# A change to a kernel

A Trainium2 kernel in raw Bass. Each change is traced through the code before it is run; then its result is given, and at the end why.

## The inputs

From the reference program:

~~~python
D_MODEL = 1024
BATCH = 1
SEQ = 1024
DEPTH = 2
DEC_BATCH = 1
DEC_SEQ = 32
PAST_LEN = 512
CHUNK = 64
QBLOCK = 128
N_A = DEPTH // 2
N_B = DEPTH - N_A
H_A = 8
DK_A = D_MODEL // (2 * H_A)
DV_A = D_MODEL // H_A
QK_A = H_A * DK_A
V_A = H_A * DV_A
IN_A = 2 * QK_A + 2 * V_A + 2 * H_A
H_B = 8
HD_B = D_MODEL // (2 * H_B)
K_B = H_B * 2 * HD_B
V_B = H_B * 2 * HD_B
Q_B = H_B * 2 * HD_B
D_FF = 4 * D_MODEL
EPS = 1e-6
NEG_INF = -1e30
kernel_name = 'yoco_mlstm_diffattn_stream_step'
_drawn_inputs = setup_inputs
def setup_inputs(seed: int = 0) -> dict:
    key = jax.random.key(seed)
    ks = jax.random.split(key, 32)
    def nrm(k, shape, scale):
        return jax.random.normal(k, shape, jnp.float32) * scale
    return {
        'x_prompt': nrm(ks[0], (BATCH, SEQ, D_MODEL), 1.0),
        'x_sample': nrm(ks[1], (DEC_BATCH, DEC_SEQ, D_MODEL), 1.0),
        'cache_k': nrm(ks[2], (DEC_BATCH, PAST_LEN, H_B, 2, HD_B), 1.0),
        'cache_v': nrm(ks[3], (DEC_BATCH, PAST_LEN, H_B, 2 * HD_B), 1.0),
        'state_c': nrm(ks[4], (N_A, DEC_BATCH, H_A, DK_A, DV_A), 0.5),
        'state_n': nrm(ks[5], (N_A, DEC_BATCH, H_A, DK_A), 0.5),
        'state_m': nrm(ks[6], (N_A, DEC_BATCH, H_A), 1.0),
        'w_in_a': nrm(ks[7], (N_A, D_MODEL, IN_A), D_MODEL ** -0.5),
        'b_i_a': nrm(ks[8], (N_A, H_A), 0.1),
        'b_f_a': 3.0 + nrm(ks[9], (N_A, H_A), 0.5),
        'g_h_a': 1.0 + nrm(ks[10], (N_A, V_A), 0.02),
        'w_out_a': nrm(ks[11], (N_A, V_A, D_MODEL), V_A ** -0.5),
        'g_kv': 1.0 + nrm(ks[12], (D_MODEL,), 0.02),
        'w_kv': nrm(ks[13], (D_MODEL, K_B + V_B), D_MODEL ** -0.5),
        'w_q_b': nrm(ks[14], (N_B, D_MODEL, Q_B), D_MODEL ** -0.5),
        'lambda_q1': nrm(ks[15], (N_B, HD_B), 0.1),
        'lambda_k1': nrm(ks[16], (N_B, HD_B), 0.1),
        'lambda_q2': nrm(ks[17], (N_B, HD_B), 0.1),
        'lambda_k2': nrm(ks[18], (N_B, HD_B), 0.1),
        'g_sub_b': 1.0 + nrm(ks[19], (N_B, V_B), 0.02),
        'w_o_b': nrm(ks[20], (N_B, V_B, D_MODEL), V_B ** -0.5),
        'g_mix_pre': 1.0 + nrm(ks[21], (DEPTH, D_MODEL), 0.02),
        'g_mix_post': 1.0 + nrm(ks[22], (DEPTH, D_MODEL), 0.02),
        'g_ffn_pre': 1.0 + nrm(ks[23], (DEPTH, D_MODEL), 0.02),
        'g_ffn_post': 1.0 + nrm(ks[24], (DEPTH, D_MODEL), 0.02),
        'w_up': nrm(ks[25], (DEPTH, D_MODEL, D_FF), D_MODEL ** -0.5),
        'w_down': nrm(ks[26], (DEPTH, D_FF, D_MODEL), D_FF ** -0.5),
    }
def setup_inputs(seed=0):
    import zlib
    import numpy as np
    out = dict(_drawn_inputs(seed))
    spreads = {}
    factors = {'g_h_a': 3.607,
     'g_kv': 2.857,
     'lambda_k2': 3.9,
     'g_sub_b': 5.544,
     'g_mix_post': 2.903,
     'g_ffn_pre': 3.21,
     'g_ffn_post': 3.373}
    for name, (base, spread) in spreads.items():
        noise = np.random.default_rng([zlib.crc32(name.encode()), seed]).standard_normal(out[name].shape)
        drawn = base * np.exp(spread * noise) if base else spread * noise
        out[name] = __import__('jax').numpy.asarray(drawn.astype(out[name].dtype))
    for name, factor in factors.items():
        out[name] = (out[name] * factor).astype(out[name].dtype)
    return out
~~~

## The kernel

This version passes the check below. Parts that the changes do not touch are left out, as marked.

~~~python
from contextlib import ExitStack
import math
import concourse.bass as bass
from concourse import mybir
F32 = mybir.dt.float32
F32R = mybir.dt.float32r
ALU = mybir.AluOpType
ACT = mybir.ActivationFunctionType
AX = mybir.AxisListType.X
P = 128
D = 1024
KB = D // P
SEQ, DEC = 1024, 32
T = SEQ + DEC
NG = 3
G = T // NG
PAST = 512
H = 8
DK, DV = 64, 128
LC = 128
NT = SEQ // P
NCH = NT + 1
NPAIR = H // 2
# ... lines 24 to 50 left out
def stream_step(nc, x_prompt, x_sample, cache_k, cache_v, state_c, state_n, state_m, w_in, b_i, b_f, g_h, w_out,
# ... lines 52 to 54 left out
    with ExitStack() as ctx:
        def sb(name, shape, dt=F32, scope=ctx):
            return scope.enter_context(nc.sbuf_tensor(name, shape, dt))
        sems = {}
        def sem(name):
            if name not in sems:
                sems[name] = ctx.enter_context(nc.semaphore(name))
            return sems[name]
        X = sb("X", [P, KB, T])
        XH = sb("XH", [P, KB, T], F32R)
        XL = sb("XL", [P, KB, T], F32R)
        WR = sb("WR", [P, 2, D])
        WH = sb("WH", [P, 2, D], F32R)
        WL = sb("WL", [P, 2, D], F32R)
        RB = sb("RB", [P, T])
        STG = sb("STG", [P, 2, T])
        SQ = sb("SQ", [P, T])
        TV = sb("TV", [P, 3, NCH])
        ident = sb("ident", [P, P])
# ... lines 74 to 80 left out
        with ExitStack() as sc:
            VR = sb("VR", [P, 13, P], F32, sc)
            CK = sb("CK", [P, 4, P], F32, sc)
# ... lines 84 to 86 left out
            QL = sb("QL", [P, 2, T], F32R, sc)
            VH = sb("VH", [P, 13, P], F32R, sc)
# ... lines 89 to 91 left out
            TH = sb("TH", [P, 2, KB, P], F32R, sc)
            TL = sb("TL", [P, 2, KB, P], F32R, sc)
# ... lines 94 to 111 left out
        with ExitStack() as sc:
            WG = sb("WG", [P, KB, 16], F32, sc)
            WGH = sb("WGH", [P, KB, 40], F32R, sc)
            WGL = sb("WGL", [P, KB, 40], F32R, sc)
            RST = sb("RST", [H, T], F32, sc)
            gain_rows = sb("gain_rows", [len(GAINS) * KB, P], F32, sc)
            lam_in = sb("lam_in", [P, 4, DK], F32, sc)
            XT = sb("XT", [P, 4, D], F32, sc)
        with ExitStack() as sc:
            CH = sb("CH", [P, 2, 16, LC], F32, sc)
            RC = sb("RC", [H, 2, LC], F32, sc)
            KN = sb("KN", [P, 4 * P], F32, sc)
            VC = sb("VC", [P, H, DV + 1], F32, sc)
# ... lines 125 to 132 stand in the diff
            mask = sb("mask", [P, LC], F32, sc)
        SN = SQ[:, 0:H * DV].rearrange("p (h e) -> p h e", h=H)
        with ExitStack() as sc:
            OG = sb("OG", [P, 4, T], F32, sc)
        PS = ctx.enter_context(nc.psum_tensor("PS", [P, 8, 512], F32))
# ... lines 138 to 140 left out
        def grp(g):
            return slice(g * G, (g + 1) * G)
# ... lines 143 to 155 left out
        class Chunk:
            def __init__(self, i, m):
                self.n, self.par, self.half = 2 * i + m, m % 2, i + m // 2
                self.sample = isinstance(i, int) and self.n == NT
                self.L = DEC if self.sample else LC
                self.f = slice(0, self.L)
                self.cols = slice(SEQ, T) if self.sample else bass.ds(self.n * LC, LC)
# ... lines 163 to 168 stand in the diff
            def __init__(self, q, m):
                self.hp, self.i = (m % TPT) // (NT + 1), m % (NT + 1)
                self.n = TPT * q + m
                self.h = 2 * q + m // (NT + 1)
                self.par, self.slot = m % 2, m % 6
# ... lines 174 to 179 left out
                self.f = slice(0, self.L)
# ... lines 181 to 187 left out
            def turned(self, T4):
                out = []
                for b in range(0, len(self.blocks), 4):
                    w = min(4, len(self.blocks) - b)
                    if self.sample and b == 4:
                        out.append((PS[0:DEC, 5, 0:self.L], T4[0:DEC, self.par, 4, self.f]))
                    else:
                        out.append((PS[:, 4 + b // 4, 0:w * self.L].rearrange("p (t q) -> p t q", t=w),
                                    T4[:, self.par, b:b + w, self.f]))
                return out
            def number(self, c, w=1):
                return AS[self.f, self.slot, c:c + w]
# ... lines 200 to 210 left out
        def _(sp):
# ... lines 212 to 226 left out
            for j, v in enumerate([lq1, lk1, lq2, lk2]):
                sp.dma_start(lam_in[:, j, :], v.to_broadcast([P, DK])).then_inc(consts, 16)
# ... lines 229 to 264 left out
        def _(pe):
# ... lines 266 to 270 left out
            def unit(s, w_count, g0):
                pe.wait_ge(w_lo, w_count)
                for g in range(NG):
                    bank = PS[:, 3 * s + g, 0:G]
                    pe.wait_ge(bank_free, g0 + (g + 1))
                    for k in range(KB):
                        ws = slice(k * P, k * P + P)
                        mm = three(bank, WH[:, s, ws], WL[:, s, ws], XH[:, k, grp(g)], XL[:, k, grp(g)],
                                   k == 0, k == KB - 1)
                    mm.then_inc(mm_done, 1)
# ... lines 281 to 284 left out
            def first_pair(u0, g0, split, n=2):
                pe.wait_ge(w_lo, u0 + n)
                pe.wait_ge(bank_free, g0 + RING)
                for k in range(KB):
                    pe.wait_ge(sem("x_lo"), KB * SPLITS[split] + k + 1)
                    ws = slice(k * P, k * P + P)
                    for s in range(n):
                        for g in range(NG):
                            mm = three(PS[:, 3 * s + g, 0:G], WH[:, s, ws], WL[:, s, ws], XH[:, k, grp(g)],
                                       XL[:, k, grp(g)], k == 0, k == KB - 1)
                            if k == KB - 1:
                                mm.then_inc(mm_done, 1)
            def token_sums(name):
                pe.wait_ge(sem("sq_sum"), SUMS[name])
                for t in range(NCH):
                    L = P if t < NT else DEC
                    mm = pe.matmul(PS[0:L, 7, t:t + 1], SQ[:, t * P:t * P + L], ones[:, :], start=True, stop=True)
                mm.then_inc(sem("tok_sum"), 1)
            def spread_rms(name):
                n = NORMS[name]
                pe.wait_ge(sem("tok_pow"), n + 1)
                for t in range(NCH):
                    L = P if t < NT else DEC
                    if t == NT:
                        pe.wait_ge(sem("rb"), 3 * n + 1)
                    mm = pe.matmul(PS[:, 6 + t // 4 % 2, (t % 4) * P:(t % 4) * P + L],
                                   TV[0:L, 2, t:t + 1].to_broadcast([L, P]), ident[0:L, 0:L], start=True, stop=True)
                    if t % 4 == 3 or t == NT:
                        mm.then_inc(sem("tok_spread"), 1)
            barrier(pe, PH["load"])
            pe.wait_ge(sem("gains_in"), 16 * 7)
            pe.wait_ge(sem("ident"), 2)
            pe.transpose(PS[:, 7, 0:88], gain_rows[:, :], ident[0:88, 0:88]).then_inc(sem("gains_turned"), 1)
            with pe.Fori(0, NT // 4) as i:
                for j in range(4):
# ... lines 320 to 322 left out
                    for b in range(KB):
                        mm = pe.transpose(PS[:, 2 * (j % 2) + b // 4, (b % 4) * P:(b % 4) * P + P],
                                          XT[:, j, b * P:b * P + P], ident[:, :])
                    mm.then_inc(sem("x_turned"), 1)
# ... lines 327 to 329 left out
            for b in range(KB):
                mm = pe.transpose(PS[:, b // 4, (b % 4) * DEC:(b % 4 + 1) * DEC], XT[0:DEC, 0, b * P:b * P + P], ident[0:DEC, 0:DEC])
            mm.then_inc(sem("x_turned"), 1)
            pe.wait_ge(sem("wg_lo"), 1)
            for g in range(NG):
                pe.wait_ge(sem("x_lo0"), -(-(g + 1) * G // P))
                for k in range(KB):
                    mm = three(PS[0:40, 5 - g, 0:G], WGH[:, k, :], WGL[:, k, :], XH[:, k, grp(g)], XL[:, k, grp(g)],
                               k == 0, k == KB - 1)
                mm.then_inc(sem("gates_mm"), 1)
# ... lines 340 to 342 left out
            unit(1, 2, 3)
            dense(U_PROJ, G_PROJ, 16)
            unit(0, FILL0, 3 * (FILL0 - 1))
# ... lines 346 to 362 stand in the diff
                                   CH[r, C.par, h // 2, C.f], start=True, stop=True)
                mm.then_inc(sem("c_scores"), 1)
            def numerator(C):
                pe.wait_ge(sem("c_vc"), C.n + 1)
                pe.wait_ge(sem("c_vc2"), C.n + 1)
                pe.wait_ge(sem("c_cols"), C.n + 1)
                pe.wait_ge(sem("c_qi"), C.n + 1)
# ... lines 370 to 399 stand in the diff
                for h in range(H):
                    mm = pe.transpose(PS[:, 5 + h // 4, (h % 4) * C.L:(h % 4 + 1) * C.L], HN[C.f, h, :], ident[C.f, C.f])
                mm.then_inc(sem("c_hT"), 1)
            def fill(C, g):
                s = (C.par + 1) % 2
                pe.wait_ge(w_lo, C.n + (FILL0 + 1))
                pe.wait_ge(bank_free, 3 * C.n + (RING + 3 * FILL0 + g))
                for k in range(KB):
                    ws = slice(k * P, k * P + P)
                    mm = three(PS[:, 7, 0:G], WH[:, s, ws], WL[:, s, ws], XH[:, k, grp(g)], XL[:, k, grp(g)],
                               k == 0, k == KB - 1)
                mm.then_inc(mm_done, 1)
# ... lines 412 to 423 left out
            pe.sem_inc(sem("c_hT"), 1)
# ... lines 425 to 432 left out
            pe.wait_ge(sem("cs_in"), 64)
# ... lines 434 to 438 left out
            def boundary(name, u0, g0):
# ... lines 440 to 447 left out
            def mlp(l, u0, g0):
                def group(j, first=False):
                    for m in range(3 if first else 0, 4):
                        unit(m % 2, 8 * j + (u0 + m + 1), 36 * j + (g0 + 3 * m))
                    for d in range(4):
                        s = d % 2
                        pe.wait_ge(w_lo, 8 * j + (u0 + 5 + d))
                        for b in range(2):
                            for g in range(NG):
                                pe.wait_ge(bank_free, 36 * j + (g0 + 12 + 6 * d + 3 * b + g + 1))
                                for k in range(4):
# ... lines 459 to 461 left out
                                    mm = three(PS[:, 3 * b + g, 0:G], WH[:, s, ws], WL[:, s, ws],
                                               HH[:, k, grp(g)], HL[:, k, grp(g)], k == 0, k == 3)
                                mm.then_inc(mm_done, 1)
# ... lines 465 to 470 left out
            def rows_of(s, v3):
                pe.wait_ge(bank_free, RING + G_KV + 3 + v3)
                pe.wait_ge(sem("kv_rows"), v3)
                for t in range(NT):
                    mm = pe.transpose(PS[:, 6 + t // 4, (t % 4) * P:(t % 4) * P + P], STG[:, s, t * P:t * P + P],
                                      ident[:, :])
                    if t % 4 == 3:
                        mm.then_inc(sem("kv_turned"), 1)
                pe.wait_ge(sem("kv_rows"), v3 + 1)
                pe.transpose(PS[0:DEC, 6, 0:P], STG[:, s, SEQ:T], ident[:, :]).then_inc(sem("kv_turned"), 1)
# ... lines 481 to 487 left out
            def att_scores(t, first):
                for m in range(2):
# ... lines 490 to 499 left out
                    if t.sample:
                        if m == 0:
                            pe.wait_ge(sem("kc_lo"), t.h + 1)
                        pe.sem_inc(sem("sample_step"), 1)
                    for c in range(0, t.keys, 512):
# ... lines 505 to 509 left out
                        if not t.sample and c + w == t.keys:
                            pe.matmul(PS[t.f, t.bank(m, c), w - P:w], MA[r, :], MB[r, :], start=False, stop=False,
                                      skip_group_check=True)
                        pe.matmul(out, QH[r, t.hp, qs], kl, start=False, stop=False)
                        mm = pe.matmul(out, QL[r, t.hp, qs], kh, start=False, stop=True)
                    mm.then_inc(sem("a_scores"), 1)
            def att_turn(t):
                pe.wait_ge(sem("a_tlo"), t.n)
                pe.wait_ge(sem("a_comb"), t.n + 1)
                if t.sample:
                    pe.sem_inc(sem("sample_step"), 1)
                for b, K in t.blocks:
                    mm = pe.transpose(PS[0:K, 4 + b // 4, (b % 4) * t.L:(b % 4 + 1) * t.L],
                                      P0[t.f, t.par, b * P:b * P + K], ident[t.f, t.f])
                mm.then_inc(sem("a_turned"), 1)
            def att_values(t, first):
# ... lines 526 to 532 left out
                if t.sample:
                    pe.wait_ge(sem("vc_lo"), t.h + 1)
                    pe.sem_inc(sem("sample_step"), 1)
                for b, K in t.blocks:
                    k = slice(0, K)
                    mm = three(PS[t.f, 6, 0:P], TH[k, t.par, b, t.f], TL[k, t.par, b, t.f], VH[k, t.v0 + b, :],
                               VL[k, t.v0 + b, :], b == 0, b == len(t.blocks) - 1)
                mm.then_inc(sem("a_out"), 1)
            def att_out(t, end):
                pe.wait_ge(sem("a_oc"), t.n + (1 if end else 2))
                pe.wait_ge(sem("a_on"), t.n + 1)
                if t.sample:
                    pe.sem_inc(sem("sample_step"), 1)
                pe.transpose(PS[:, 6, P:P + t.L], ON[t.f, t.par, :], ident[t.f, t.f]).then_inc(sem("a_oT"), 1)
            def att_fill(q, t):
# ... lines 548 to 555 left out
                for k in range((i0 % 24) // 3, (i0 % 24) // 3 + 4):
                    ws = slice(k * P, k * P + P)
                    mm = three(PS[:, 7, 0:G], WH[:, s, ws], WL[:, s, ws], XH[:, k, grp(g)], XL[:, k, grp(g)],
                               k == 0, k == KB - 1)
                if i0 % 24 == 12:
                    mm.then_inc(mm_done, 1)
            def att_cache(q, t):
                pe.wait_ge(sem("ck_in"), 32 * q + (16 * t.hp + 16))
                pe.wait_ge(bank_free, 6 * q + (RING + G_Q + 3 * (t.hp + 1)))
                for b in range(4):
                    mm = pe.transpose(PS[:, 7, b * P:b * P + P], CK[:, b, :], ident[:, :])
                mm.then_inc(sem("a_ckT"), 1)
# ... lines 568 to 596 left out
            for t in range(NCH):
                L = P if t < NT else DEC
# ... lines 599 to 601 left out
                for b in range(KB):
                    mm = pe.transpose(PS[0:L, 2 * (t % 4) + b // 4, (b % 4) * P:(b % 4) * P + P],
                                      X[:, b, t * P:t * P + L], ident[:, :])
                mm.then_inc(sem("y_turned"), 1)
        @block.scalar
        def _(act):
            mm_done, bank_free, w_hi = sem("mm_done"), sem("bank_free"), sem("w_hi")
            def split_hi(s, u2, g):
# ... lines 610 to 612 left out
                act.activation(WH[:, s, :], WR[:, s, :], ACT.Copy).then_inc(w_hi, 1)
            def square(src, s, g):
                act.activation(STG[:, s, grp(g)], src, ACT.Square).then_inc(sem("squared"), 1)
            def take_rms(name):
                n = NORMS[name]
                for b, c in enumerate((slice(0, 512), slice(512, SEQ), slice(SEQ, T))):
                    act.wait_ge(sem("tok_spread"), 3 * n + b + 1)
                    act.activation(RB[:, c], PS[:, 6 + b % 2, 0:c.stop - c.start], ACT.Copy).then_inc(sem("rb"), 1)
            act.sem_inc(sem("x_cp_a"), 2)
            barrier(act, PH["load"])
            act.wait_ge(sem("gains_turned"), 1)
            act.activation(GN[:, :], PS[:, 7, 0:88], ACT.Copy).then_inc(sem("gains"), 1)
            def weights_hi():
# ... lines 626 to 628 left out
                act.activation(WGH[:, :, 0:8], WG[:, :, 0:8], ACT.Copy).then_inc(sem("wg_hi"), 1)
                act.activation(WGH[:, :, 32:40], WG[:, :, 8:16], ACT.Copy).then_inc(sem("wg_hi"), 1)
            def tile(t):
                return (slice(t * P, t * P + P), P) if t < NT else (slice(SEQ, T), DEC)
            def x_tile(t):
# ... lines 634 to 640 left out
                act.activation(X[:, 0:4, c], PS[:, 2 * (t % 2), 0:4 * L].rearrange("p (b t) -> p b t", b=4), ACT.Copy)\
                    .then_inc(sem("x_cp_a"), 1)
            def x_hi(t):
                c, L = tile(t)
                act.wait_ge(sem("x_scaled"), t + 1)
                act.activation(XH[:, :, c], XG[:, t % 2, :, 0:L], ACT.Copy).then_inc(sem("x_hi0"), 1)
# ... lines 647 to 676 left out
            act.dma_start(gate_s.rearrange("r h t -> h r t"), rows[0:H, 0:2, :]).then_inc(sem("gate_st"), 16)
            act.dma_start(m_prompt[0].rearrange("b h -> h b"), rows[0:H, R_M, SEQ - 1:SEQ]).then_inc(sem("m_st"), 16)
            act.dma_start(m_sample[0].rearrange("b h -> h b"), rows[0:H, R_M, T - 1:T]).then_inc(sem("m_st"), 16)
            act.wait_ge(sem("cs_zero"), 1)
# ... lines 681 to 689 stand in the diff
                    stored_unit(i, s, 6 * i + 3 * s, proj_s[2 * i + s])
            def load_qkv(C):
                act.dma_start(CH[:, C.par, :, C.f], proj_s[0:16, :, C.cols].rearrange("b p t -> p b t"))\
                    .then_inc(sem(f"ch_in{C.par}"), 16)
            def load_exponents(C):
                act.dma_start(DT[:, :, C.f], gate_s[0][:, C.cols].unsqueeze(0).to_broadcast([P, H, C.L]))\
                    .then_inc(sem("dt_in"), 16)
            def load_inter(C):
                for a in range(2):
                    act.dma_start(QI[64 * a:64 * a + 64, :, C.f],
                                  gate_s[1].rearrange("(p a) t -> a p t", a=2)[a][:, C.cols].unsqueeze(0)
                                  .to_broadcast([64, NPAIR, C.L])).then_inc(sem("qi_in"), 16)
            def load_rows(C):
                act.dma_start(RC[:, :, C.f], rows[0:H, 2:4, C.cols]).then_inc(sem("rc_in"), 16)
# ... lines 704 to 712 left out
            def chunk_in(C):
                act.wait_ge(sem("c_turned"), C.n + 1)
                act.activation(KN[C.f, :], PS[C.f, 6, :], ACT.Copy, scale=K_SCALE).then_inc(sem("c_kn"), 1)
                act.activation(VC[C.f, 0:4, 0:DV], PS[C.f, 0, :].rearrange("p (h e) -> p h e", h=4), ACT.Copy)\
# ... lines 717 to 719 left out
                for h in range(H):
                    act.activation(DT[C.f, h, C.f], DT[C.f, h, C.f], ACT.Exp, bias=MS[C.f, C.par, 0, h:h + 1])\
                        .then_inc(sem("c_dt"), 1)
# ... lines 723 to 732 stand in the diff
                load_exponents(N)
                if N2 is not None:
                    act.wait_ge(sem("c_scores"), C.n + 1)
# ... lines 736 to 738 left out
                load_inter(N)
                chunk_in(N)
                if N2 is not None:
# ... lines 742 to 748 stand in the diff
                for m in range(2):
                    step(Chunk(i, m), Chunk(i, m + 1), Chunk(i, m + 2), True)
            step(Chunk(NT // 2 - 1, 0), Chunk(NT // 2 - 1, 1), Chunk(NT // 2, 0), True)
            step(Chunk(NT // 2 - 1, 1), Chunk(NT // 2, 0), None, False)
# ... lines 753 to 761 stand in the diff
            act.wait_ge(sem("c_qi"), NT + 1)
            act.wait_ge(sem("c_scores"), NT + 1)
            act.wait_ge(sem("stg0"), 16 * 12)
            act.wait_ge(sem("stg1"), 16 * 12)
# ... lines 766 to 779 stand in the diff
                    if ahead:
                        split_hi(1 - s, i + (u0 // 2 + s), 6 * i + (g0 + 3 * s))
                    for g in range(NG):
# ... lines 783 to 790 left out
            act.wait_ge(sem("st_out"), 128)
            act.wait_ge(sem("m_st"), 32)
            def boundary(name, pre, u0, g0):
                if pre:
                    split_hi(1, u0 // 2, g0)
                take_rms(name + "y")
                if pre:
                    for k in range(KB):
                        act.wait_ge(sem("x_new"), KB * BOUNDS[name] + k + 1)
                        act.activation(XH[:, k, :], X[:, k, :], ACT.Copy, scale=gcol(pre, k)).then_inc(sem("x_hi"), 1)
# ... lines 801 to 804 left out
                    if name in RAW_PAIR:
                        split_hi(0, u0 // 2 + 1, g0 + 3)
                        split_hi(1, u0 // 2 + 1, g0 + 6)
                    take_rms(name + "x")
            def mlp(l, u0, g0):
                def group(j, first=False, last=False):
                    for m in range(4):
                        if not (first and m < 3):
                            split_hi((m + 1) % 2, 4 * j + (u0 // 2 + (m + 1) // 2), 36 * j + (g0 + 3 * m))
# ... lines 814 to 838 left out
            def kv_unit(i, s, h, dp, ds_, keys, behind_split=None):
# ... lines 840 to 846 left out
                for b in range(2):
                    act.wait_ge(sem("kv_turned"), 6 * i + (3 * s + b + 1))
                    act.activation(OT[:, s, 4 * b:4 * b + 4, :], PS[:, 6 + b, :].rearrange("p (t c) -> p t c", t=4),
                                   ACT.Copy).then_inc(sem("kv_rows"), 1)
                act.wait_ge(sem("kv_turned"), 6 * i + (3 * s + 3))
                act.activation(OT[0:DEC, s, NT, :], PS[0:DEC, 6, 0:P], ACT.Copy).then_inc(sem("kv_rows"), 1)
# ... lines 853 to 863 left out
            def queries_in(blocks):
                for k in blocks:
                    act.activation(XH[:, k, :], X[:, k, :], ACT.Copy, scale=gcol("mix_pre1", k)).then_inc(sem("x_hi"), 1)
# ... lines 867 to 884 left out
            def split_k(h1, a_scores):
# ... lines 886 to 888 left out
                act.activation(KH[:, 0:SEQ], KR[:, 0:SEQ], ACT.Copy).then_inc(sem("k_hi"), 1)
            def split_q(h, s, g):
                act.wait_ge(bank_free, 3 * h + (RING + G_Q + g + 1))
                act.activation(QH[:, s, grp(g)], QR[:, grp(g)], ACT.Copy).then_inc(sem("q_hi"), 1)
            def att_extras(q, t, first, last):
                h, more = t.h, not (last and t.hp == 1)
                if t.i == 0:
# ... lines 896 to 898 left out
                    act.activation(KH[:, SEQ:SCOL], PS[:, 7, :], ACT.Copy).then_inc(sem("kc_hi"), 1)
                    split_hi(t.hp, q + (U_Q // 2 + 1), 6 * q + (G_Q + 3 * (t.hp + 1)))
                if t.i == 1:
# ... lines 902 to 904 left out
                    act.activation(VH[:, 0:NT, :], VR[:, 0:NT, :], ACT.Copy).then_inc(sem("v_hi"), 1)
# ... lines 906 to 909 left out
                if t.i == 3:
# ... lines 911 to 915 left out
                    act.activation(VH[0:DEC, NT + 4, :], VR[0:DEC, NT + 4, :], ACT.Copy).then_inc(sem("vc_hi"), 1)
# ... lines 917 to 942 left out
            def att_exp(t, m, first):
# ... lines 944 to 949 left out
                act.activation(dst, t.score(m), ACT.Exp, bias=t.number(m),
                               accum_out=t.number(4 + m)).then_inc(sem("a_exp"), 1)
# ... lines 952 to 993 left out
            act.wait_ge(sem("a_otc"), TPT * NPAIR)
            act.activation(XH[:, KB - 1, :], OTS, ACT.Copy, scale=gcol("sub", KB - 1)).then_inc(sem("x_hi"), 1)
# ... lines 996 to 999 left out
            for t in range(NCH):
                act.wait_ge(sem("y_turned"), t + 1)
                act.activation(y_half(t, 0), PS[0:P if t < NT else DEC, 2 * (t % 4), :], ACT.Copy).then_inc(sem("y_out_a"), 1)
        @block.vector
        def _(dve):
# ... lines 1005 to 1008 left out
            def add_square(s, g, n):
                dve.wait_ge(sem("squared"), n)
                dve.tensor_tensor(SQ[:, grp(g)], SQ[:, grp(g)], STG[:, s, grp(g)], ALU.add).then_inc(sem("sq_sum"), 1)
            def token_rms(name):
# ... lines 1013 to 1017 left out
                else:
                    dve.wait_ge(sem("x_sumsq"), NCH)
                    dve.sem_inc(sem("tok_var"), 1)
                dve.wait_ge(sem("tok_var"), 2 * n + 1)
                dve.tensor_scalar(TV[:, 1, :], TV[:, 0, :], 1.0 / D, EPS, ALU.mult, ALU.add).then_inc(sem("tok_var"), 1)
            def x_lo(k, gain, name):
# ... lines 1024 to 1029 left out
                dve.scalar_tensor_tensor(XL[:, k, :], src, gcol(gain, k), XH[:, k, :].bitcast(F32),
                                         ALU.mult, ALU.subtract).then_inc(sem("x_lo"), 1)
# ... lines 1032 to 1036 left out
            dve.sem_inc(bank_free, RING)
            dve.sem_inc(sem("x_cp_d"), 2)
# ... lines 1039 to 1048 left out
            def x_tile(t):
# ... lines 1050 to 1056 left out
                dve.tensor_tensor(XG[:, t % 2, :, 0:L], X[:, :, c], GN[:, g0:g0 + KB].unsqueeze(2).to_broadcast([P, KB, L]),
                                  ALU.mult).then_inc(sem("x_scaled"), 1)
# ... lines 1059 to 1108 left out
            gl(dve.tensor_scalar(li, li, bg[:, 0:1], None, ALU.add))
            gl(dve.tensor_scalar(lf, lf, bg[:, 1:2], None, ALU.add))
            gl(dve.tensor_scalar(gg, lf, -1.0, None, ALU.mult))
            dve.tensor_tensor(tmp, lf, gg, ALU.max).then_inc(sem("g_abs"), 1)
            dve.wait_ge(sem("g_exp"), 1)
            dve.tensor_scalar(tmp, tmp, 1.0, None, ALU.add).then_inc(sem("g_one"), 1)
# ... lines 1115 to 1118 left out
            gl(dve.tensor_tensor_scan(fc, RST[:, :], lf, 0.0, ALU.mult, ALU.add))
            gl(dve.tensor_tensor_scan(rows[0:H, R_M, 0:SEQ], rows[0:H, R_LF, 0:SEQ], rows[0:H, R_LI, 0:SEQ], 0.0,
                                      ALU.add, ALU.max))
            dve.tensor_tensor_scan(rows[0:H, R_M, SEQ:T], rows[0:H, R_LF, SEQ:T], rows[0:H, R_LI, SEQ:T], bg[:, 2:3],
                                   ALU.add, ALU.max).then_inc(sem("g_m"), 1)
# ... lines 1124 to 1127 left out
            gl(dve.tensor_tensor(gg, li, fc, ALU.subtract))
            gl(dve.tensor_tensor(u_, fc, m_, ALU.subtract))
            dve.tensor_tensor(rows[0:H, R_INTER, 0:SEQ].rearrange("h (c t) -> h c t", c=NT),
                              rows[0:H, R_U, 0:SEQ].rearrange("h (c t) -> h c t", c=NT),
# ... lines 1132 to 1141 stand in the diff
                    proj_unit(i, s, 6 * i + 3 * s, 16 * i)
            proj_unit(8, 0, 48, 16 * 8)
            def masked(C):
                dve.wait_ge(sem("dt_in"), 16 * C.n + 16)
                dve.wait_ge(sem("sel"), 2)
                dve.tensor_tensor(DT[C.f, :, C.f], DT[C.f, :, C.f], mask[C.f, C.f].unsqueeze(1).to_broadcast([C.L, H, C.L]),
                                  ALU.add).then_inc(sem("c_masked"), 1)
            def inter(C):
                dve.wait_ge(sem("qi_in"), 32 * C.n + 32)
                dve.wait_ge(sem(f"ch_in{C.par}"), 16 * C.half + 16)
                dve.tensor_copy(DEC4[:, :], QI[:, :, C.L - 1]).then_inc(sem("c_dec"), 1)
                dve.wait_ge(sem("c_dec"), C.n + 1)
# ... lines 1154 to 1160 stand in the diff
            def weighted(C):
                dve.wait_ge(sem("c_scores"), C.n + 1)
                dve.wait_ge(sem("c_dt"), 8 * C.n + 8)
                for a in range(2):
                    dve.scalar_tensor_tensor(SD[C.f, a:H:2, C.f], PS[C.f, 3 + a, 0:4 * C.L].rearrange("p (h t) -> p h t", h=4),
                                             K_SCALE, DT[C.f, a:H:2, C.f], ALU.mult, ALU.mult).then_inc(sem("c_sd"), 1)
                dve.wait_ge(sem("c_kn"), C.n + 1)
                k3 = KN[C.f, :].rearrange("p (h d) -> p h d", h=H)
                dve.tensor_tensor(k3, k3, DT[C.f, :, C.L - 1:C.L].to_broadcast([C.L, H, DK]), ALU.mult)\
                    .then_inc(sem("c_kw"), 1)
            def cl(C, k, ins):
# ... lines 1172 to 1196 stand in the diff
                cl(C, 5, dve.tensor_tensor(C.number(5), C.number(3), C.number(3), ALU.mult))
                cl(C, 6, dve.tensor_tensor(C.number(5), C.number(5), C.number(4), ALU.mult))
                cl(C, 7, dve.tensor_scalar(C.number(5), C.number(5), 1.0 / DV, EPS, ALU.mult, ALU.add))
            def normed(C):
                dve.wait_ge(sem("c_pow"), C.n + 1)
                cl(C, 8, dve.tensor_tensor(C.number(7), C.number(6), C.number(3), ALU.mult))
                dve.tensor_tensor(HN[C.f, :, :], HN[C.f, :, :], C.number(7).unsqueeze(2).to_broadcast([C.L, H, DV]),
                                  ALU.mult).then_inc(sem("c_hs"), 1)
            def output(C):
                dve.wait_ge(sem("c_hT"), C.n + 2)
                dve.tensor_copy(Y[:, :, C.cols].rearrange("p (b h) t -> p b h t", b=2),
                                PS[:, 5:7, 0:4 * C.L].rearrange("p b (h t) -> p b h t", h=4)).then_inc(sem("c_y"), 1)
            def take_o(C, g):
                s = (C.par + 1) % 2
                if g == 0:
                    dve.wait_ge(sem(f"stg{s}"), 16 * C.half + 16 * (8 + C.par))
                dve.wait_ge(mm_done, 3 * C.n + (3 * FILL0 + g + 1))
                dve.tensor_tensor(STG[:, s, grp(g)], PS[:, 7, 0:G], RB[:, grp(g)], ALU.mult).then_inc(bank_free, 1)
            def step(C, N, filled):
# ... lines 1216 to 1228 left out
                if filled:
                    take_o(C, 2)
                    split_lo((C.par + 1) % 2, C.n + (FILL0 + 3))
# ... lines 1232 to 1247 left out
            for k in range(KB):
                if k == 0:
                    dve.wait_ge(sem("c_y"), NCH + 2)
# ... lines 1251 to 1273 left out
            def boundary(name, post, pre, u0=None, g0=None):
# ... lines 1275 to 1278 left out
                for k in range(KB):
                    if k < POOL_Y:
                        dve.tensor_tensor(Y[:, k, :], Y[:, k, :], RB[:, :], ALU.mult).then_inc(sem("y_scaled_d"), 1)
# ... lines 1282 to 1299 left out
            def mlp(l, u0, g0):
                def group(j, first=False, last=False):
# ... lines 1302 to 1308 left out
                    for m in range(4):
                        if not (first and m < 3):
                            split_lo((m + 1) % 2, 8 * j + (u0 + m + 2))
                        for g in range(NG):
# ... lines 1313 to 1320 left out
                            dve.scalar_tensor_tensor(MT[:, n % 2, :], PS[:, 3 * (m % 2) + g, 0:G], 0.0, RB[:, grp(g)],
                                                     ALU.max, ALU.mult).then_inc(bank_free, 1)
# ... lines 1323 to 1328 left out
                    for d in range(4):
                        if not (last and l == 1 and d == 3):
                            split_lo((d + 1) % 2, 8 * j + (u0 + d + 6))
                        for b in range(2):
                            for g in range(NG):
# ... lines 1334 to 1336 left out
                                dve.tensor_tensor(y, y, PS[:, 3 * b + g, 0:G], ALU.add).then_inc(bank_free, 1)
# ... lines 1338 to 1467 left out
            pool.memset(ident[:, :], 0.0).then_inc(sem("ident"), 1)
            pool.wait_ge(sem("ident"), 1)
            pool.affine_select(out=ident[:, :], in_=ident[:, :], compare_op=ALU.not_equal, fill=1.0, base=0,
                               pattern=[[-1, P]], channel_multiplier=1).then_inc(sem("ident"), 1)
# ... lines 1472 to 1578 left out
~~~

## The check

Each version is built for the chip and then run in the instruction-level simulator with its race detector on. The run must end, and the outputs must be finite and agree with the reference within bounds. A version can fail by a data race, a semaphore race, a deadlock, NaN or inf, wrong values, a read of memory that it has not written, or a refusal by the build. The simulator fills memory that was never written with NaN and refuses most reads of bytes that still belong to an earlier tile.

## Change 1, to the kernel above

~~~diff
--- before.py
+++ after.py
@@ -125,8 +125,8 @@
             DT = sb("DT", [P, H, LC], F32, sc)
             SD = sb("SD", [P, H, LC], F32, sc)
             QI = sb("QI", [P, NPAIR, LC], F32, sc)
-            CB = sb("CB", [P, NPAIR, 2, DV + 1], F32, sc)
-            CS = sb("CS", [P, NPAIR, 2, DV + 1], F32, sc)
+            CB = sb("CB", [P, NPAIR, DV + 1], F32, sc)
+            CS = sb("CS", [P, NPAIR, DV + 1], F32, sc)
             HN = sb("HN", [P, H, DV], F32, sc)
             MS = sb("MS", [P, 2, 8, H], F32, sc)
             DEC4 = sb("DEC4", [P, NPAIR], F32, sc)
@@ -163,6 +163,9 @@
                 self.state = CS if self.sample else CB
             def number(self, c):
                 return MS[self.f, self.par, c, :]
+            def summed(self, h, w=DV + 1):
+                o = (h // 2 if h < 6 else 0) * (DV + 1)
+                return PS[self.f, h % 2 if h < 6 else 2 + 3 * (h % 2), o:o + w]
         FILL0 = U_PROJ + 17
         TPT = 2 * (NT + 1)
         class Tile:
@@ -346,17 +349,17 @@
             def turn_in(C):
                 pe.wait_ge(sem(f"ch_in{C.par}"), 16 * C.half + 16)
                 pe.wait_ge(sem("rc_in"), 16 * C.n + 16)
-                pe.wait_ge(sem("c_hn"), 2 * C.n + 2)
-                pe.wait_ge(sem("c_qn"), C.n + 1)
+                pe.wait_ge(sem("c_hn"), 4 * C.n + 4)
+                pe.wait_ge(sem("c_qn"), 4 * C.n + 4)
                 pe.wait_ge(sem("c_y"), C.n + 1)
                 for b in range(4):
                     pe.transpose(PS[C.f, 6, b * P:b * P + P], CH[:, C.par, 4 + b, C.f], ident[:, :])
                 for b in range(H):
                     pe.transpose(PS[C.f, b // 4, (b % 4) * P:(b % 4) * P + P], CH[:, C.par, 8 + b, C.f], ident[:, :])
-                pe.transpose(PS[C.f, 2, 0:H], RC[:, 0, C.f], ident[0:H, 0:H])
-                pe.transpose(PS[C.f, 2, H:2 * H], RC[:, 1, C.f], ident[0:H, 0:H]).then_inc(sem("c_turned"), 1)
+                pe.transpose(PS[C.f, 2, 496:496 + H], RC[:, 0, C.f], ident[0:H, 0:H])
+                pe.transpose(PS[C.f, 2, 496 + H:512], RC[:, 1, C.f], ident[0:H, 0:H]).then_inc(sem("c_turned"), 1)
             def scores(C):
-                pe.wait_ge(sem("c_upd"), 5 * C.n + 5)
+                pe.wait_ge(sem("c_upd"), 4 * C.n + 4)
                 for h in range(H):
                     r = slice(64 * (h % 2), 64 * (h % 2) + 64)
                     mm = pe.matmul(PS[C.f, 3 + h % 2, (h // 2) * C.L:(h // 2 + 1) * C.L], CH[r, C.par, 4 + h // 2, C.f],
@@ -370,30 +373,29 @@
                 pe.wait_ge(sem("c_sd"), 2 * C.n + 2)
                 S = C.state
                 for p in range(NPAIR):
-                    b, o = p // 2, 256 * (p % 2)
-                    pe.matmul(PS[C.f, b, o:o + 256], QI[:, p, C.f], S[:, p, :, 0:DV], start=True, stop=False,
-                              skip_group_check=True)
-                    pe.matmul(PS[C.f, 2, 2 * p:2 * p + 2], QI[:, p, C.f], S[:, p, :, DV], start=True, stop=False,
-                              skip_group_check=True)
+                    if p == NPAIR - 1:
+                        pe.wait_ge(sem("c_y"), C.n + 2)
                     for a in range(2):
-                        h = 2 * p + a
-                        pe.matmul(PS[C.f, b, o + a * P:o + a * P + P], SD[C.f, h, C.f], VC[C.f, h, 0:DV],
-                                  start=False, stop=True, skip_group_check=True)
-                        mm = pe.matmul(PS[C.f, 2, h:h + 1], SD[C.f, h, C.f], VC[C.f, h, DV:DV + 1],
+                        r = slice(64 * a, 64 * a + 64)
+                        pe.matmul(C.summed(2 * p + a), QI[r, p, C.f], S[r, p, :], start=True, stop=False,
+                                  skip_group_check=True)
+                    for a in range(2):
+                        mm = pe.matmul(C.summed(2 * p + a), SD[C.f, 2 * p + a, C.f], VC[C.f, 2 * p + a, :],
                                        start=False, stop=True, skip_group_check=True)
                 mm.then_inc(sem("c_num"), 1)
             def contribution(C):
-                pe.wait_ge(sem("c_y"), C.n + 2)
                 pe.wait_ge(sem("c_kw"), C.n + 1)
                 for p in range(NPAIR):
-                    k = KN[C.f, p * P:p * P + P]
-                    pe.matmul(PS[:, 3 + p // 2, 256 * (p % 2):256 * (p % 2) + 256], k, VC[C.f, 2 * p:2 * p + 2, 0:DV],
-                              start=True, stop=True)
-                    mm = pe.matmul(PS[:, 5, p:p + 1], k, VC[C.f, 2 * p, DV:DV + 1], start=True, stop=True)
+                    for a in range(2):
+                        h = 2 * p + a
+                        mm = pe.matmul(PS[64 * a:64 * a + 64, 3 + p // 3, (p % 3) * (DV + 1):(p % 3 + 1) * (DV + 1)],
+                                       KN[C.f, h * DK:(h + 1) * DK], VC[C.f, h, :], start=True, stop=True,
+                                       skip_group_check=True)
                 mm.then_inc(sem("c_kv"), 1)
             def turn_out(C, last=False):
+                pe.wait_ge(sem("c_qn"), 4 * C.n + 8)
                 if last:
-                    pe.wait_ge(sem("c_upd"), 5 * C.n + 10)
+                    pe.wait_ge(sem("c_upd"), 4 * C.n + 8)
                 else:
                     pe.wait_ge(sem("c_kn"), C.n + 2)
                 pe.wait_ge(sem("c_hs"), C.n + 1)
@@ -681,9 +683,9 @@
             sc_, sn_ = state_c[0, 0], state_n[0, 0]
             for a in range(2):
                 r = slice(64 * a, 64 * a + 64)
-                act.dma_start(CS[r, :, a, 0:DV], sc_.rearrange("(q a) d e -> a d q e", a=2)[a]).then_inc(sem("cs_in"), 16)
+                act.dma_start(CS[r, :, 0:DV], sc_.rearrange("(q a) d e -> a d q e", a=2)[a]).then_inc(sem("cs_in"), 16)
                 with nc.allow_non_contiguous_dma(reason="one normaliser column"):
-                    act.dma_start(CS[r, :, a, DV:DV + 1], sn_.rearrange("(q a) (d o) -> a d q o", a=2, o=1)[a])\
+                    act.dma_start(CS[r, :, DV:DV + 1], sn_.rearrange("(q a) (d o) -> a d q o", a=2, o=1)[a])\
                         .then_inc(sem("cs_in"), 16)
             with act.Fori(1, 8) as i:
                 for s in range(2):
@@ -723,10 +725,17 @@
             def chunk_out(C):
                 act.wait_ge(sem("c_num"), C.n + 1)
                 act.wait_ge(sem("c_hT"), C.n + 1)
-                for b in range(2):
-                    act.activation(HN[C.f, 4 * b:4 * b + 4, :], PS[C.f, b, :].rearrange("p (h e) -> p h e", h=4), ACT.Copy)\
-                        .then_inc(sem("c_hn"), 1)
-                act.wait_ge(sem("c_hn"), 2 * C.n + 4)
+                for a in range(2):
+                    act.activation(HN[C.f, a:6:2, :], PS[C.f, a, 0:3 * (DV + 1)].rearrange("p (h e) -> p h e", h=3)[:, :, 0:DV],
+                                   ACT.Copy).then_inc(sem("c_hn"), 1)
+                for a in range(2):
+                    act.activation(HN[C.f, 6 + a, :], PS[C.f, 2 + 3 * a, 0:DV], ACT.Copy).then_inc(sem("c_hn"), 1)
+                for a in range(2):
+                    act.activation(C.number(2)[:, a:6:2], PS[C.f, a, DV:3 * (DV + 1):DV + 1], ACT.Copy)\
+                        .then_inc(sem("c_qn"), 1)
+                for a in range(2):
+                    act.activation(C.number(2)[:, 6 + a:7 + a], PS[C.f, 2 + 3 * a, DV:DV + 1], ACT.Copy).then_inc(sem("c_qn"), 1)
+                act.wait_ge(sem("c_hn"), 4 * C.n + 8)
                 act.activation(SN[C.f, :, :], HN[C.f, :, :], ACT.Square).then_inc(sem("c_sn"), 1)
             def step(C, N, N2, filled):
                 act.wait_ge(sem("c_kw"), C.n + 1)
@@ -742,7 +751,8 @@
                     load_rows(N2)
                 if filled:
                     stored_unit(C.half + (8 + C.par), (C.par + 1) % 2, 3 * C.n + 3 * FILL0, proj_s[C.n + 17], True)
-            act.sem_inc(sem("c_hn"), 2)
+            act.sem_inc(sem("c_hn"), 4)
+            act.sem_inc(sem("c_qn"), 4)
             chunk_in(Chunk(0, 0))
             load_rows(Chunk(0, 1))
             with act.Fori(0, NT // 2 - 1) as i:
@@ -753,9 +763,9 @@
             def state_out(S, c_o, n_o):
                 for a in range(2):
                     r = slice(64 * a, 64 * a + 64)
-                    act.dma_start(c_o.rearrange("(q a) d e -> a d q e", a=2)[a], S[r, :, a, 0:DV]).then_inc(sem("st_out"), 16)
+                    act.dma_start(c_o.rearrange("(q a) d e -> a d q e", a=2)[a], S[r, :, 0:DV]).then_inc(sem("st_out"), 16)
                     with nc.allow_non_contiguous_dma(reason="one normaliser column"):
-                        act.dma_start(n_o.rearrange("(q a) (d o) -> a d q o", a=2, o=1)[a], S[r, :, a, DV:DV + 1])\
+                        act.dma_start(n_o.rearrange("(q a) (d o) -> a d q o", a=2, o=1)[a], S[r, :, DV:DV + 1])\
                             .then_inc(sem("st_out"), 16)
             def load_o(k):
                 act.dma_start(OG[:, k % 4, :], proj_s[16 + k]).then_inc(sem(f"og_in{k % 4}"), 16)
@@ -766,14 +776,14 @@
             for k in range(4):
                 load_o(k)
             chunk_out(Chunk(NT // 2, 0))
-            act.wait_ge(sem("c_upd"), 5 * NT + 5)
+            act.wait_ge(sem("c_upd"), 4 * NT + 4)
             state_out(CB, c_prompt[0, 0], n_prompt[0, 0])
             for k in range(KB):
                 act.wait_ge(sem("h_gated"), k + 1)
                 act.activation(XH[:, k, :], Y[:, k, :], ACT.Copy).then_inc(sem("x_hi"), 1)
                 if k < 4:
                     load_o(k + 4)
-            act.wait_ge(sem("c_upd"), 5 * NT + 10)
+            act.wait_ge(sem("c_upd"), 4 * NT + 8)
             state_out(CS, c_sample[0, 0], n_sample[0, 0])
             def dense_hi(g0, u0):
                 def one(i, s, ahead=True):
@@ -1132,10 +1142,9 @@
                               MP[:, 0:NT].unsqueeze(2).to_broadcast([H, NT, LC]), ALU.add)
             dve.tensor_scalar(rows[0:H, R_INTER, SEQ:T], rows[0:H, R_U, SEQ:T], MP[:, NT:NCH], None, ALU.add)\
                 .then_inc(sem("g_inter"), 1)
-            dve.memset(CS[:, :, :, :], 0.0).then_inc(sem("cs_zero"), 1)
-            dve.memset(CB[:, :, :, :], 0.0).then_inc(sem("c_upd"), 5)
+            dve.memset(CS[:, :, :], 0.0).then_inc(sem("cs_zero"), 1)
+            dve.memset(CB[:, :, :], 0.0).then_inc(sem("c_upd"), 4)
             dve.memset(VC[:, :, DV:DV + 1], 1.0)
-            dve.sem_inc(sem("c_qn"), 1)
             dve.sem_inc(sem("c_y"), 2)
             with dve.Fori(1, 8) as i:
                 for s in range(2):
@@ -1154,7 +1163,7 @@
                 dve.tensor_tensor(QI[:, :, C.f], CH[:, C.par, 0:4, C.f], QI[:, :, C.f], ALU.mult).then_inc(sem("c_qi"), 1)
             def chunk_in(C):
                 dve.wait_ge(sem("c_turned"), C.n + 1)
-                dve.tensor_copy(MS[C.f, C.par, 0:2, :], PS[C.f, 2, 0:2 * H].rearrange("p (r h) -> p r h", r=2))\
+                dve.tensor_copy(MS[C.f, C.par, 0:2, :], PS[C.f, 2, 496:512].rearrange("p (r h) -> p r h", r=2))\
                     .then_inc(sem("c_cols"), 1)
                 dve.tensor_copy(VC[C.f, 4:8, 0:DV], PS[C.f, 1, :].rearrange("p (h e) -> p h e", h=4))\
                     .then_inc(sem("c_vc2"), 1)
@@ -1172,25 +1181,17 @@
                 ins.then_inc(sem("c_den"), 1)
                 dve.wait_ge(sem("c_den"), 8 * C.n + k)
             def denominator(C):
-                dve.wait_ge(sem("c_num"), C.n + 1)
-                dve.tensor_copy(C.number(2), PS[C.f, 2, 0:H]).then_inc(sem("c_qn"), 1)
-                dve.wait_ge(sem("c_qn"), C.n + 2)
+                dve.wait_ge(sem("c_qn"), 4 * C.n + 8)
                 cl(C, 1, dve.scalar_tensor_tensor(C.number(4), C.number(2), -1.0, C.number(2), ALU.mult, ALU.max))
                 cl(C, 2, dve.tensor_tensor(C.number(4), C.number(4), C.number(1), ALU.max))
                 cl(C, 3, dve.reciprocal(C.number(3), C.number(4)))
             def update(C):
-                S, u0 = C.state, 5 * C.n + 5
-                s3 = S[:, :, :, :].rearrange("p q a b -> p q (a b)")
-                dve.tensor_tensor(s3, s3, DEC4[:, :].unsqueeze(2).to_broadcast([P, NPAIR, 2 * (DV + 1)]), ALU.mult)\
-                    .then_inc(sem("c_upd"), 1)
+                S = C.state
                 dve.wait_ge(sem("c_kv"), C.n + 1)
-                dve.wait_ge(sem("c_upd"), u0 + 1)
-                for a in range(2):
-                    r = slice(64 * a, 64 * a + 64)
-                    out = S[r, :, a, 0:DV].rearrange("p (b q) e -> p b q e", b=2)
-                    new = PS[r, 3:5, :].rearrange("p b (q x e) -> p b q x e", q=2, x=2)[:, :, :, a, :]
-                    dve.tensor_tensor(out, out, new, ALU.add).then_inc(sem("c_upd"), 1)
-                    dve.tensor_tensor(S[r, :, a, DV], S[r, :, a, DV], PS[r, 5, 0:NPAIR], ALU.add).then_inc(sem("c_upd"), 1)
+                for p in range(NPAIR):
+                    new = PS[:, 3 + p // 3, (p % 3) * (DV + 1):(p % 3 + 1) * (DV + 1)]
+                    dve.scalar_tensor_tensor(S[:, p, :], S[:, p, :], DEC4[:, p:p + 1], new, ALU.mult, ALU.add)\
+                        .then_inc(sem("c_upd"), 1)
             def variance(C):
                 dve.wait_ge(sem("c_sn"), C.n + 1)
                 cl(C, 4, dve.reduce_sum(C.number(4), SN[C.f, :, :], AX))
~~~

### Trace

Step 1. Hunks in order.
- CB and CS lose the axis of size 2 and become [P, 4, 129].
- `summed(h)` is new. Heads 0 to 5 go to bank h%2 at offset (h//2)*129, head 6 to bank 2, head 7 to bank 5.
- `turn_in`: waits become c_hn 4n+4 and c_qn 4n+4; gate rows move to bank 2 columns 496:512.
- `scores`: c_upd 4n+4.
- `numerator`: K=64 state products, then SD products over 129 columns; c_y n+2 is waited before p=3.
- `contribution`: eight M=64 products in banks 3 and 4; its c_y wait is gone.
- `turn_out`: new wait c_qn 4n+8; last waits c_upd 4n+8.
- ACT: state DMAs, `chunk_out` (4 c_hn, 4 c_qn), initial increments of 4, state_out slices and c_upd waits.
- DVE: memsets, c_upd start 4, no c_qn increment, `chunk_in` columns, `denominator` wait, `update` with four fused operations.

Step 2. Layout of the sums. Heads 0, 2, 4 occupy bank 0 at 0, 129, 258, ending at 387. Heads 1, 3, 5 do the same in bank 1. Heads 6 and 7 take 0:129 of banks 2 and 5. Every end is below 512, and 496:512 of bank 2 is disjoint from 0:129.

Step 3. Do the start flags destroy a sum? For p=0: QI into bank 0 (start), QI into bank 1 (start), SD into bank 0, SD into bank 1. For p=1 the start in bank 0 clears the bits of head 0, but head 0 has already had its last product. The Trainium skill's PSUM page states that `first_mm` clears bits over the bank and written quadrants and leaves data alone. For p=3 banks 2 and 5 hold one group each. The gate rows in bank 2 are complete transposes and have been copied out: `numerator` waits c_cols n+1. Sums survive.

Step 4. State algebra. `QI[r, p]` with r = 64a:64a+64 holds head 2p+a, since load_inter fills half a from "(p a)". `S[r, p, :]` is loaded from "(q a) d e -> a d q e"[a], the same head. The contribution puts KN columns h*64 to h*64+64 at partitions 64a, bank 3+p//3, offset (p%3)*129: p=0,1,2 in bank 3, p=3 at offset 0 in bank 4. `update` reads exactly those slices over all 128 partitions, both halves written. DEC4 is QI's last column before the multiply by q, per partition and pair, so `DEC4[:, p:p+1]` is the decay for both heads. S*decay + new equals the older two-stage result. One SBUF tensor, one SBUF scalar and one PSUM tensor are legal on VectorE.

Step 5. ACT reads. `PS[C.f, a, DV:387:129]` gives 128, 257, 386, three values for `number(2)[:, a:6:2]`. Heads 6 and 7 come from column 128 of banks 2 and 5. All eight entries are written. HN gets heads a, a+2, a+4, then 6 and 7. Nothing unwritten is read.

Step 6. c_hn and c_qn counts. Both start at 4 and gain 4 per chunk, all on ACT. turn_in(0) needs 4 and 4. After chunk_out(0) both are 8, which denominator(0), turn_out(0) and turn_in(1) need. For n=4: denominator needs 24 = 4+5*4. For n=8: 40 = 4+9*4. The removed DVE increment has no surviving partner in printed lines.

Step 7. c_upd counts. Start 4; scores(0) needs 4, scores(1) needs 8. After chunk 7 the value is 36, the wait 4*NT+4 is 36. After the sample chunk it is 40, matching 4*NT+8 and last's 4*8+8.

Step 8. Bank 5 now has a new writer in `numerator`. Is output(C-1), which reads banks 5 and 6, done? c_y starts at 2, so c_y >= n+2 means outputs 0 to n-1 are complete, and this wait stands before head 7's first product. Can ACT's read of bank 5 be overwritten by turn_out(C)? `pe.wait_ge(sem("c_qn"), 4 * C.n + 8)` covers the column read; the HN read is covered by c_hs, behind c_sn, behind c_hn 4n+8. For chunk 0, bank 5 was last used by the projection unit with s=1, whose DVE read precedes c_sd in DVE order, and numerator waits c_sd.

Step 9. Bank 2: ACT reads head 6 of C, DVE reads 496:512 of N. turn_in(N) waits c_hn and c_qn 4n+8, so DVE's read starts only after ACT's reads. Banks 0 and 1 follow the same gates, with c_vc and c_vc2 before numerator. Banks 3 and 4: contribution follows c_sd; scores(N) follows all four updates.

Step 10. Could the earlier c_y wait close a cycle? numerator(C) needs output(C-1), which needs turn_out(C-1). chunk_out(C) already needs c_hT n+1, that is turn_out(C-1). A cycle would arise if DVE reached output(C-1) only after denominator(C). The DVE step body is left out, so that placement is not visible; output(C-1) at the end of its own step gives no cycle. denominator(C) now waits for ACT, and ACT needs c_kw(C), c_scores and c_hT n+1 beforehand, all produced earlier by the other queues.

Step 11. DVE hazards in `update`. The four operations touch disjoint S[:, p, :], so the dropped c_upd wait has no pair left inside. The next update reads S after weighted(N) waits c_scores, which PE issues after c_upd 4N+4. Numerator's read of S precedes update: denominator waits c_qn, ACT issued that after c_num. In addition c_kv must now be met. DEC4 is read by all four operations and rewritten by inter(N); that is a write after an in-order read on one queue. What separates the two is in the left-out step body.

Step 12. PE tiles. QI at rows 0:64 and 64:128 write banks of different parity (2 and 5 for the last pair), so two different row tiles in succession do not share a bank. In the prompt chunks SD uses K=128 and occupies every row. In the sample chunk SD uses rows 0:32 and adds into bank 1, after a QI product from rows 64:128 into bank 1, with one SD product into bank 0 between. The Trainium skill measured collisions for row tiles of one tiling mode, and these have different tile heights; it does not say what mixed heights do. It does state that matmuls finish in program order. This is a residual doubt. Contribution writes column tiles 0 and 64 to disjoint partitions of one bank, which the skill allows. M=64 at partition 64 and N=129 are within limits.

Step 13. Initial data: CB is zeroed with c_upd +4; CS is zeroed, then four DMAs give cs_in 64. The slices cover S[r, :, 0:129] completely, and state_out mirrors them.

Step 14. Weighing. No certain fault appears. Possible ones are the unseen position of output in the DVE step (a deadlock), the sample chunk's mixed row tiles, and DEC4. The riskiest new access is head 7's sum in bank 5; `pe.wait_ge(sem("c_y"), C.n + 2)` before it and the c_qn wait in turn_out close it. The forecast is that the version passes.

Verdict before the run: it passes the check (chance of passing: 77 in 100).

### Result

The version passed the check. It also gave the right result on a Trainium2 chip.

## Why change 1 passed

A near version failed with a data race:

~~~text
PsumBankConflict: PSUM bank conflict (core 0): PE WRITE(PS) and the earlier PE WRITE(PS) both use PSUM bank 2, partitions 0-31, and nothing orders them: the earlier instruction is PE instruction #1413 and engine PE is only synchronized with PE instructions through #1400. PSUM collision: two Tensor Engine matmuls from different row tiles (stationary operands at SBUF partitions 0 and 64, tiling mode 64x128) write the same PSUM bank quadrant (partitions 0-127 and 0-127) without ordering. The PE array runs different row tiles of one tiling mode concurrently; on trn2 this is NRT error 1004 (PSUM_COLLISION) at 4 or more fp32 columns per matmul and silently wrong sums at 1-2 columns.
[cut]
~~~

From that version to this one (the hunks that bear on the fault; 5 others are left out):

~~~diff
--- before.py
+++ after.py
@@ -165,6 +165,6 @@
                 return MS[self.f, self.par, c, :]
             def summed(self, h, w=DV + 1):
-                o = (h // 2 if h < 6 else h % 2) * (DV + 1)
-                return PS[self.f, h % 2 if h < 6 else 2, o:o + w]
+                o = (h // 2 if h < 6 else 0) * (DV + 1)
+                return PS[self.f, h % 2 if h < 6 else 2 + 3 * (h % 2), o:o + w]
         FILL0 = U_PROJ + 17
         TPT = 2 * (NT + 1)
@@ -374,17 +374,15 @@
                 S = C.state
                 for p in range(NPAIR):
+                    if p == NPAIR - 1:
+                        pe.wait_ge(sem("c_y"), C.n + 2)
                     for a in range(2):
                         r = slice(64 * a, 64 * a + 64)
                         pe.matmul(C.summed(2 * p + a), QI[r, p, C.f], S[r, p, :], start=True, stop=False,
                                   skip_group_check=True)
-                        if p == NPAIR - 1:
-                            mm = pe.matmul(C.summed(2 * p + a), SD[C.f, 2 * p + a, C.f], VC[C.f, 2 * p + a, :],
-                                           start=False, stop=True, skip_group_check=True)
-                    for a in range(2 if p < NPAIR - 1 else 0):
-                        pe.matmul(C.summed(2 * p + a), SD[C.f, 2 * p + a, C.f], VC[C.f, 2 * p + a, :],
-                                  start=False, stop=True, skip_group_check=True)
+                    for a in range(2):
+                        mm = pe.matmul(C.summed(2 * p + a), SD[C.f, 2 * p + a, C.f], VC[C.f, 2 * p + a, :],
+                                       start=False, stop=True, skip_group_check=True)
                 mm.then_inc(sem("c_num"), 1)
             def contribution(C):
-                pe.wait_ge(sem("c_y"), C.n + 2)
                 pe.wait_ge(sem("c_kw"), C.n + 1)
                 for p in range(NPAIR):
~~~

It could most easily break on row tiles. The two state products of a pair use `QI[r, p, C.f]` at partitions 0 and 64. The Trainium skill's PSUM page says that two TensorE writes from different row tiles of one tiling mode collide in one bank and quadrant. Only software keeps them apart.

`h % 2 if h < 6 else 2 + 3 * (h % 2)` keeps them apart. Rows 0:64 write bank 0 or 2 and rows 64:128 write bank 1 or 5, so no bank receives state products from both row tiles in one numerator.

The near version used `h % 2 if h < 6 else 2`, which put heads 6 and 7 both in bank 2, at columns 0 and 129. Its message names bank 2, stationary operands at partitions 0 and 64, and mode 64x128. The pair is likely the two `QI` products of p=3; the message gives a number only for the earlier one. It had issued head 6's `SD` product between them, and the checker did not take that as ordering. Disjoint columns did not help, since the rule goes by bank and quadrant.

Bank 5 also holds turned output, so `pe.wait_ge(sem("c_y"), C.n + 2)` now stands before p=3 instead of in `contribution`. A version without that move: not run.

The trace in hindsight. The forecast was right. Step 12 decided it: the two row tiles "write banks of different parity (2 and 5 for the last pair)". Step 14 instead called head 7's sum in bank 5 the riskiest access and named the c_y and c_qn waits; that ordering risk is also real.



Steps 10 and 11 rested on the left-out DVE step body. The passing run settles the deadlock doubt and, for the race detector, the one about DEC4. Step 12's doubt about mixed row-tile heights in the sample chunk raised no error in the simulator, and the chip gave the right result; neither states a general rule for mixed heights.

To carry over. When K=64 matmuls of one tiling mode on row halves 0 and 64 are packed into PSUM, check that no bank and quadrant receives both row tiles without a wait or an explicit drain between them. Neither disjoint columns nor another matmul issued between them satisfied the checker here.
